# A change to a kernel

A Trainium2 kernel in raw Bass. Each change is traced through the code before it is run; then its result is given, and at the end why.

## The inputs

From the reference program:

~~~python
D_MODEL = 1024
BATCH = 1
SEQ = 512
DEPTH = 1
DEC_BATCH = 8
DEC_SEQ = 4
PAST_LEN = 1024
PAGE_SIZE = 128
GLA_HEADS = 4
GLA_DK = 64
GLA_DV = 128
GLA_GATE_RANK = 16
GLA_TAU = 16.0
GLA_CHUNK = 16
GLA_WIDTH = GLA_HEADS * GLA_DV
NSA_HEADS = 8
NSA_KV_GROUPS = 2
NSA_REP = NSA_HEADS // NSA_KV_GROUPS
NSA_DH = 64
NSA_WIDTH = NSA_HEADS * NSA_DH
KV_WIDTH = NSA_KV_GROUPS * NSA_DH
CMP_STRIDE = 16
CMP_LEN = 2 * CMP_STRIDE
SEL_BLOCK = 64
SEL_PER = SEL_BLOCK // CMP_STRIDE
SEL_TOP_N = 16
WINDOW = 512
Q_BLOCK = 64
D_FF = 2816
CONV_W = 3
RMS_EPS = 1e-6
BIG = 1e30
IN_SIZES = (GLA_HEADS * GLA_DK, GLA_HEADS * GLA_DK, GLA_WIDTH, GLA_GATE_RANK, GLA_WIDTH,
            NSA_WIDTH, KV_WIDTH, KV_WIDTH, KV_WIDTH, KV_WIDTH, KV_WIDTH, KV_WIDTH, 3 * NSA_HEADS)
D_IN = sum(IN_SIZES)
kernel_name = "hymba_gla_nsa_convffn_step"
~~~

The reference program's inputs, by name, type and shape:

~~~text
x_prompt: float32 [1, 512, 1024]
x_sample: float32 [8, 4, 1024]
cache_kv: float32 [1, 80, 128, 4, 2, 64]
cache_win: float32 [1, 8, 512, 2, 2, 64]
state_gla: float32 [1, 8, 4, 64, 128]
state_conv: float32 [1, 8, 2, 2816]
page_table: int32 [8, 8]
c_prompt: float32 [1, 1024]
c_sample: float32 [8, 1024]
norm1: float32 [1, 1024]
norm2: float32 [1, 1024]
w_ada: float32 [1, 1024, 6144]
b_ada: float32 [1, 6144]
w_in: float32 [1, 1024, 2856]
w_gla_a: float32 [1, 16, 256]
b_gla_a: float32 [1, 256]
gla_norm: float32 [1, 512]
q_norm: float32 [1, 64]
kc_norm: float32 [1, 64]
ks_norm: float32 [1, 64]
kw_norm: float32 [1, 64]
w_ck: float32 [1, 32, 64, 64]
w_cv: float32 [1, 32, 64, 64]
nsa_norm: float32 [1, 512]
w_out: float32 [1, 1024, 1024]
w_up: float32 [1, 1024, 2816]
w_gate: float32 [1, 1024, 2816]
conv_w: float32 [1, 3, 2816]
conv_b: float32 [1, 2816]
w_down: float32 [1, 2816, 1024]
~~~

## The kernel

This version passes the check below. Parts that the changes do not touch are left out, as marked.

~~~python
from contextlib import ExitStack
import numpy as np
import concourse.bass as bass
from concourse import mybir
F32 = mybir.dt.float32
I32 = mybir.dt.int32
F32R = mybir.dt.float32r
ALU = mybir.AluOpType
ACT = mybir.ActivationFunctionType
AX = mybir.AxisListType
P = 128
D = 1024
KD = D // P
SEQ = 512
NB = 8
TS = 4
NS = NB * TS
# ... lines 18 to 21 left out
QT = SEQ // P
# ... lines 23 to 40 left out
DF = 2816
FT = DF // P
EPS = 1e-6
BIG = 1e30
SEQS = 1 + NB
# ... lines 46 to 76 left out
    at, cols = 0, {}
# ... lines 78 to 126 left out
class Steps:
    def __init__(self, eng, sem):
        self.eng, self.sem, self.base, self.n, self.i, self.per = eng, sem, 0, 0, None, 0
    def mark(self, ins):
        ins.then_inc(self.sem, 1)
        self.n += 1
    def settle(self):
        at = self.base + self.n
        self.eng.wait_ge(self.sem, at if self.i is None else self.i * self.per + at)
    def link(self, ins):
        self.mark(ins)
# ... lines 138 to 143 left out
def hybrid_layer(nc, A, out, cst):
    scr_gate = nc.dram_tensor("scr_gate", (2, G * R, TS, 3, PAIRS), F32, kind="Internal").ap()
    scr_o = nc.dram_tensor("scr_o", (NB, G, R, TS, DH), F32, kind="Internal").ap()
    with ExitStack() as ctx:
        def sb(name, shape, dt=F32):
            return ctx.enter_context(nc.sbuf_tensor(name, shape, dt))
        def sem(name):
            return ctx.enter_context(nc.semaphore(name))
        ctx.enter_context(nc.allow_non_contiguous_dma(reason="small gathers of gates and scalars"))
        twin = [ctx.enter_context(nc.psum_tensor(f"bank{n}", [P, 2, 512], F32)) for n in ("01", "23", "47", "56")]
        bank = [twin[n][:, h, :] for n, h in ((0, 0), (0, 1), (1, 0), (1, 1), (2, 0), (3, 0), (3, 1), (2, 1))]
        wide = twin[3]
        span = [b[:, :, :].rearrange("p h n -> p (h n)")[:, 512 - HALF:512 - HALF + TOK] for b in twin]
        shapes = {
            "feat": [P, KD, TOK],
# ... lines 159 to 161 left out
            "qk": [P, R + 4, TOK],
# ... lines 163 to 165 left out
        with ExitStack() as scope:
            feat, ring, z, gr, qk, room, cs = [scope.enter_context(nc.sbuf_tensor(n, sh, F32)) for n, sh in shapes.items()]
        same_place = {n: sb(n + "_r", sh, F32R) for n, sh in shapes.items()}
        qT, kT = qk[:, 0:R, :], qk[:, R:R + 4, :]
# ... lines 170 to 173 left out
        mod = sb("mod", [P, 6 * KD, SEQS])
        gain = sb("gain", [P, KD, SEQS])
        cols = sb("cols", [P, 74])
        conv = sb("conv", [P, FT, 20])
# ... lines 178 to 185 left out
        def at(a, *shape, rows=P):
            n = 1
            for s in shape:
                n *= s
            v = room[0:rows, a:a + n]
            if len(shape) == 2:
                return v.rearrange("p (a b) -> p a b", b=shape[1])
            if len(shape) == 3:
                return v.rearrange("p (a b c) -> p a b c", b=shape[1], c=shape[2])
            return v
        def const(name, rows=P):
            return cs[0:rows, CC[name][0]:CC[name][1]]
        def spread(ap, n):
            return ap.unsqueeze(len(ap.shape)).to_broadcast(list(ap.shape) + [n])
        def among(ap, n):
            return ap.unsqueeze(1).to_broadcast([ap.shape[0], n] + list(ap.shape[1:]))
        def per_seq(ap):
            return ap.rearrange("p (b t) -> p b t", t=TS) if len(ap.shape) == 2 \
                else ap.rearrange("p k (b t) -> p k b t", t=TS)
        ident, eps = const("ident"), const("eps")
        zf = z[:, :, :].rearrange("p a b -> p (a b)")
        cond, cexp = at(0, P, rows=SEQS * KD), at(1024, P, rows=SEQS * KD)
        frows = at(2048, DF, rows=20)
        rows = at(9984, P, rows=74)
        xn, junk = at(4864, TILES, D), at(10112, D)
        kgain = at(13856, 2, DH)
        silu = at(3584, H, TOK)
        arow = [at(n, 512) for n in (1408, 256, 1408, 18608)]
        qn = at(14000, TILES, G * R * DH)
        sqj = at(2560, 768)
        gqk = at(3328, 4, TOK)
        gaT = at(5504, TOK, rows=16)
        la, lt = at(6048, TILES, 256), at(7328, TILES, 256)
# ... lines 219 to 225 left out
        oTs, attS = at(8320, H, NS), at(8448, H, NS, rows=NS)
        S = at(0, 2, DV)
        att, kdT, kdsT, utmp = at(256, 2, 2, P), at(768, 2, P), at(1024, 2, P, rows=NS), at(1280, DV)
        s0 = at(16560, NB, 2, DV)
        vm = [at(6048, 4, H * DV, rows=NS), at(9696, 4, H * DV, rows=NS)]
        wga, bga = at(11264, 256, rows=16), at(11520, 256, rows=1)
# ... lines 232 to 243 left out
        sc = [z[:, n, Z_Q:Z_Q + SEQ] for n in range(4)] + [feat[:, n, 0:SEQ] for n in range(4)]
# ... lines 245 to 247 left out
        dsel, dwin = at(7168, PAST + NS, rows=PR), at(8224, WIN + NS, rows=PR)
        dpt = at(8768, 15, PR)
        kraw, dksq, dkrs, dkcn, dvT = [at(9728 + 126 * n, 2, NCS) for n in range(5)]
        dvc = at(10360, 2, P, rows=NCS)
        qbd = at(10616, 2, G, R * TS)
        pc, pg, pb = [at(10688 + 64 * n, NCS, rows=PR) for n in range(3)]
        pb = pb[:, 0:14]
        peq = at(10832, 14, rows=PR)
        drop = at(10848, NSEL, rows=PR)
        dsm = at(10864, 20, rows=PR)
        dacc = at(10888, PAIRS * P, rows=PR)
        gdec = at(13464, 3, PAIRS, rows=PR)
        act = at(0, FT, TOK)
        yT = cv = zf[:, 0:2 * TOK].rearrange("p (a b) -> p a b", a=2)
        cin = zf[:, 1088:1088 + 2 * NB * 6].rearrange("p (a b) -> p a b", a=2)
        utail = zf[:, 1184:1184 + FT * 18].rearrange("p (f c) -> p f c", c=18)
        ustage = cs[0:18, LATE:LATE + DF]
        def act_high(k):
# ... lines 266 to 269 left out
            if k < 20:
                return at(FT * TOK, 3, TOK)[:, k - 17, :]
            return cs[:, LATE + DF + (k - 20) * TOK:LATE + DF + (k - 19) * TOK]
# ... lines 273 to 275 left out
        feat_f, qk_f = feat[:, :, :].rearrange("p a b -> p (a b)"), qk[:, :, :].rearrange("p a b -> p (a b)")
        PARTS = [(0, KD), (KD, 2 * KD), (2 * KD, FT)]
# ... lines 278 to 285 left out
            c = k // KD
            low, high = down_part(s, c)
            w = slice((k - PARTS[c][0]) * P, (k - PARTS[c][0] + 1) * P)
            return low[:, w], high[:, w]
        ld_cond, ld_rows, ld_const, ld_consts, ld_x, ld_frows, ld_small = map(
            sem, ("ld_cond", "ld_rows", "ld_const", "ld_consts", "ld_x", "ld_frows", "ld_small"))
        ld_place = [sem(f"ld_place{n}") for n in range(4)]
# ... lines 293 to 299 stand in the diff
            sem, ("qsq_ok", "qss_ok", "qrs_ok", "qn_ok", "q_t", "qT_ok", "k_t", "kT_ok", "kv_ok"))
        gexp_ok, gate_ok = map(sem, ("gexp_ok", "gate_ok"))
        la_out, la_ok, lal_ok, lag_ok, b_out, dl_ok, ex_ok, glaq_ok = map(
            sem, ("la_out", "la_ok", "lal_ok", "lag_ok", "b_out", "dl_ok", "ex_ok", "glaq_ok"))
        dec_ok, keyc_ok, att_out, att_ok, o_out, o_ok = map(
            sem, ("dec_ok", "keyc_ok", "att_out", "att_ok", "o_out", "o_ok"))
        ld_s0, vm_ok, sg_out, sg_ok = map(sem, ("ld_s0", "vm_ok", "sg_out", "sg_ok"))
        gla_over, ld_wk, ld_wv = map(sem, ("gla_over", "ld_wk", "ld_wv"))
        bd_zero = [sem("bd_zero_k"), sem("bd_zero_v")]
        st, st_y = sem("st"), sem("st_y")
        st_gla, st_gate = sem("st_gla"), sem("st_gate")
        cmp_pe, cmp_dve, cmp_act = map(sem, ("cmp_pe", "cmp_dve", "cmp_act"))
        cs_out, cs_ok, ce_ok, cp_ok, cpt_out, cpt_ok = map(
            sem, ("cs_out", "cs_ok", "ce_ok", "cp_ok", "cpt_out", "cpt_ok"))
        hb_free, hb_ok, s_out, s_ok, e_ok, f_ok, t_out, ta_ok, td_ok = map(
            sem, ("hb_free", "hb_ok", "s_out", "s_ok", "e_ok", "f_ok", "t_out", "ta_ok", "td_ok"))
        pv_out, op_out, osq_ok, ov_ok, ss_out, orr_ok, mg_t, ones_ok = map(
            sem, ("pv_out", "op_out", "osq_ok", "ov_ok", "ss_out", "orr_ok", "mg_t", "ones_ok"))
        ld_k, ld_kw, v_free, passed = [sem("ld_k0"), sem("ld_k1")], sem("ld_kw"), sem("v_free"), sem("passed")
        ld_v, dt_out, dt_act, dq_ok = map(sem, ("ld_v", "dt_out", "dt_act", "dq_ok"))
        da_pe, da_dve, da_act = map(sem, ("da_pe", "da_dve", "da_act"))
        st_o, ld_o = map(sem, ("st_o", "ld_o"))
        mx_act, mx_dve, mx_t, mx_ok = map(sem, ("mx_act", "mx_dve", "mx_t", "mx_ok"))
        gs_ok, init_ok = sem("gs_ok"), sem("init_ok")
        ld_w = [sem(f"ld_w{k}") for k in range(2)]
        ld_u = [[sem(f"ld_u{k}{j}") for j in range(2)] for k in range(2)]
        ld_d = [[sem(f"ld_d{k}{c}") for c in range(3)] for k in range(2)]
        w_high_ok, w_split, u_high_ok, u_split, d_high_ok, d_split = map(
            sem, ("w_high_ok", "w_split", "u_high_ok", "u_split", "d_high_ok", "d_split"))
        fh_ok, fl_ok, ah_ok, al_ok = map(sem, ("fh_ok", "fl_ok", "ah_ok", "al_ok"))
        y_ok, res_ok, a_ok = [[sem(f"{n}_ok{k}") for k in range(2)] for n in ("y", "res", "a")]
        y_out, yt_out = map(sem, ("y_out", "yt_out"))
        u_out, cv_ok, cvd_ok, gel_ok = map(sem, ("u_out", "cv_ok", "cvd_ok", "gel_ok"))
        ut_t, ut_ok = sem("ut_t"), sem("ut_ok")
        dve_steps, act_steps = sem("dve_steps"), sem("act_steps")
# ... lines 335 to 340 left out
        def pt_home(u):
            r, br, t, g = ATT[u]
            first = pt[br][g][:, t * P:(t + 1) * P]
            return bass.AP(tensor=first.tensor, offset=first.offset, ap=[first.ap[0], [384, t + 1], [1, P]])
        DONE = []
        done_a = done_u = done_s = 0
        for n, item in enumerate(STREAM):
            mine = [u for u in UNITS if u[1] == n]
# ... lines 349 to 354 stand in the diff
            return arow[(0 if m < 4 else 2) + m % 2]
        def stream_slot(n):
            p = PLACE[n]
            return ring[:, p, :] if p < 2 else zf[:, (p - 2) * SLOT:(p - 1) * SLOT]
        def loaded(n):
            return ld_place[PLACE[n]], 16 * PLACE[:n + 1].count(PLACE[n])
        def unit_bank(n):
# ... lines 362 to 381 left out
        def _(sp):
# ... lines 383 to 386 left out
            sp.dma_start(cond[0:KD, :], A["c_prompt"].rearrange("s (k p) -> (s k) p", p=P)).then_inc(ld_cond, 16)
            sp.dma_start(cond[KD:SEQS * KD, :], A["c_sample"].rearrange("s (k p) -> (s k) p", p=P)).then_inc(ld_cond, 16)
            sp.dma_start(cs[:, 0:FIRST], cst[:, 0:FIRST]).then_inc(ld_const, 16)
            for name, first, n in (("norm1", 0, 8), ("norm2", 8, 8), ("b_ada", 16, 48), ("gla_norm", 66, 4)):
                sp.dma_start(rows[first:first + n, :],
                             A[name].rearrange("l (k p) -> (l k) p", p=P)).then_inc(ld_rows, 16)
            for name, row in (("kc_norm", 64), ("q_norm", 65)):
                for g in range(G):
                    sp.dma_start(rows[row:row + 1, g * DH:(g + 1) * DH], A[name]).then_inc(ld_rows, 16)
            nsa_rows = A["nsa_norm"].rearrange("l (g r d) -> (l r) g d", g=G, r=R)
            for g in range(G):
                sp.dma_start(rows[70:74, g * DH:(g + 1) * DH], nsa_rows[:, g, :]).then_inc(ld_rows, 16)
            w_ada = A["w_ada"].rearrange("l (k p) n -> (l p) k n", p=P)
            w_in = A["w_in"].rearrange("l (k p) n -> (l p) k n", p=P)
            for n, item in enumerate(STREAM):
                former = [m for m in range(n) if PLACE[m] == PLACE[n]]
                if former:
                    sp.wait_ge(*DONE[former[-1]])
                c0, width = (item[1] * 512, 512) if item[0] == "a" else item[1:]
                sp.dma_start(stream_slot(n)[:, 0:KD * width].rearrange("p (k n) -> p k n", k=KD),
                             (w_ada if item[0] == "a" else w_in)[:, :, c0:c0 + width]).then_inc(loaded(n)[0], 16)
# ... lines 408 to 419 stand in the diff
                    sp.dma_start(frows[19:20, :], A["conv_b"]).then_inc(ld_frows, 16)
                    sp.dma_start(wga[:, :], A["w_gla_a"][0]).then_inc(ld_small, 16)
                    sp.dma_start(bga[:, :], A["b_gla_a"]).then_inc(ld_small, 16)
                    for j, name in enumerate(("ks_norm", "kw_norm")):
                        sp.dma_start(kgain[:, j, :], A[name][0].partition_broadcast(P)).then_inc(ld_small, 16)
                    sp.dma_start(table[:, :],
                                 A["page_table"].rearrange("b n -> (b n)").unsqueeze(0)).then_inc(ld_small, 16)
                    sp.dma_start(cs[:, FIRST:CW], cst[:, FIRST:CW]).then_inc(ld_consts, 16)
            for kv, name, done, ld in ((1, "w_cv", DONE[-2], ld_wv), (0, "w_ck", DONE[-1], ld_wk)):
                sp.wait_ge(*done)
                for g in range(G):
                    sp.dma_start(wc[kv][g * DH:(g + 1) * DH, :, g * DH:(g + 1) * DH],
                                 A[name][0].rearrange("j d e -> d j e")).then_inc(ld, 16)
# ... lines 433 to 436 left out
            cache = A["cache_kv"].rearrange("l n p a g d -> (l n) p (a g d)")
            window = A["cache_win"].rearrange("l b (t p) a g d -> (l b) p t (a g d)", p=P)
            def page_numbers(i, s):
                return [sp.value_load(table[0:1, bass.ds(i * 2 * PAGES + (s * PAGES + n), 1)],
                                      min_val=0, max_val=A["cache_kv"].shape[1] - 1) for n in range(PAGES)]
# ... lines 442 to 470 left out
            w_out = A["w_out"][0]
            sp.wait_ge(da_pe, 8 * (PAIRS - 1) + 3)
            primed(sp, v_free, PAIRS)
            sp.dma_start(x[:, 0:QT, :], A["x_prompt"].rearrange("b (t p) d -> (b p) t d", p=P)).then_inc(ld_x, 16)
            sp.dma_start(x[0:NS, QT, :], A["x_sample"].rearrange("b t d -> (b t) d")).then_inc(ld_x, 16)
# ... lines 476 to 486 left out
            w_ug = [A[n][0].rearrange("(k p) n -> p k n", p=P) for n in ("w_up", "w_gate")]
            for n in range(FT):
# ... lines 489 to 492 left out
            w_down = A["w_down"][0].rearrange("(k p) n -> p k n", p=P)
            y_p, y_s = out[0].rearrange("b (t p) d -> (b p) t d", p=P), out[1].rearrange("b t d -> (b t) d")
            def load_down(n):
                for c, (k0, k1) in enumerate(PARTS):
                    if n == 0:
                        sp.wait_ge(u_out, 2 * (FT - 2) + c + 1)
                    elif n == 1:
                        sp.wait_ge(u_out, 2 * FT)
# ... lines 501 to 517 left out
                store_result(n)
            sp.wait_ge(st, 16 * 12)
            sp.wait_ge(st_y, 16 * (2 + 2 * KD))
            sp.wait_ge(st_gla, 32)
            sp.wait_ge(st_gate, 16 * NB)
            sp.wait_ge(st_o, GD + 16 * 2 * NB)
            for s in (ld_cond, ld_const, ld_consts):
                sp.wait_ge(s, 16)
# ... lines 526 to 531 stand in the diff
            pool.wait_ge(o_ok, 2 * QT)
            for b in range(NB // 2):
                pool.tensor_scalar(vm[0][:, b, :], z[0:NS, QT, 0:H * DV], const("seqmask", NS)[:, b:b + 1], None,
                                   ALU.mult).then_inc(vm_ok, 1)
            pool.wait_ge(sg_out, 2)
            for b in range(NB // 2):
                pool.tensor_scalar(vm[1][:, b, :], z[0:NS, QT, 0:H * DV],
                                   const("seqmask", NS)[:, NB // 2 + b:NB // 2 + b + 1], None,
# ... lines 540 to 589 left out
            for k in range(5, KD):
                pool.wait_ge(fh_ok, 9 + k + 1)
                pool.tensor_tensor(rounded(feat[:, k, 0:SEQ]), feat[:, k, 0:SEQ], high_part(qk[:, k, 0:SEQ]),
                                   ALU.subtract).then_inc(fl_ok, 1)
            for n in range(1, FT):
# ... lines 595 to 598 left out
                    pool.wait_ge(d_high_ok, 3 * n + c + 1)
                    pool.tensor_tensor(rounded(low), low, high_part(high), ALU.subtract).then_inc(d_split, 1)
        @block.tensor
        def _(pe):
            def flip(dst, src, n=P):
                return pe.transpose(dst, src, ident[0:n, 0:n])
            pe.wait_ge(ld_const, 16)
            pe.wait_ge(ld_rows, 16 * 10)
# ... lines 607 to 620 stand in the diff
            def ada_group(m):
                n = STREAM.index(("a", m))
                pe.wait_ge(*loaded(n))
                w = stream_slot(n)[:, 0:KD * 512].rearrange("p (k n) -> p k n", k=KD)
                if m == 4:
                    pe.wait_ge(unit_act, EARLY // 2)
                    pe.wait_ge(unit_dve, EARLY // 2)
                if m >= 2:
                    pe.wait_ge(mod_ok, m - 1)
                for k in range(KD):
                    band = slice((k % 4) * BAND, (k % 4 + 1) * BAND)
                    last = pe.matmul(ada_bank(m)[band, :], cT[:, k, :], w[:, k, :],
                                     start=(k < 4), stop=(k >= 4), skip_group_check=True)
                last.then_inc(ada_out, 1)
            def ada_flip(m):
                pe.wait_ge(ada_row, m + 1)
                for e in range(4):
                    last = pe.matmul(ada_bank(m)[:, e * SEQS:(e + 1) * SEQS], ada_rows(m)[:, e * P:(e + 1) * P],
                                     const("fold"), start=True, stop=True)
                last.then_inc(ada_t, 1)
            def unit_product(u):
# ... lines 642 to 648 left out
                if kind == "t":
                    t = dst[1]
                    for k in range(KD):
                        last = pe.matmul(b[0:ROWS[t], 0:width], feat[:, k, t * P:t * P + ROWS[t]],
                                         w[:, k, 0:width], start=(k == 0), stop=(k == KD - 1))
                else:
                    for k in range(KD):
                        last = pe.matmul(b[0:width, :], w[:, k, c0:c0 + width], feat[:, k, 0:SEQ],
                                         start=(k == 0), stop=(k == KD - 1))
# ... lines 658 to 663 stand in the diff
                                             w[:, k, c0:c0 + width], feat[:, k, SEQ:TOK],
# ... lines 665 to 683 stand in the diff
            pe.wait_ge(ld_small, 80)
            pe.wait_ge(samp_ok, 2)
            pe.wait_ge(ld_consts, 16)
            for t in range(TILES):
                dst = bank[4 + t // 2][0:ROWS[t], (t % 2) * 256:(t % 2 + 1) * 256]
                pe.matmul(dst, gaT[:, t * P:t * P + ROWS[t]], wga[:, :], start=True, stop=False)
                last = pe.matmul(dst, const("tri", 1)[:, 0:ROWS[t]], bga[:, :], start=False, stop=True)
            last.then_inc(la_out, 1)
            unit_product(EARLY)
            unit_product(EARLY + 1)
            ada_group(4)
# ... lines 695 to 704 left out
            ada_flip(4)
            ada_group(5)
            pe.wait_ge(glaq_ok, 1)
            for step in range(2 * QT):
# ... lines 709 to 715 left out
                flip(bank[4][:, 2 * P:3 * P], keyc[u][:, NCH - 1, :]).then_inc(att_out, 1)
                if step in (1, 3):
                    ada_flip(5 + step // 2)
                    ada_group(6 + step // 2)
                unit_product(EARLY + 4 + step)
                if step == 5:
                    ada_flip(7)
                    ada_group(8)
# ... lines 724 to 743 left out
            for p in range(2):
                last = flip(bank[6][0:NS, p * P:(p + 1) * P], kds[:, p, :])
# ... lines 746 to 760 left out
            for h in range(H):
                last = flip(bank[6][0:NS, h * P:(h + 1) * P], oTs[:, h, :])
# ... lines 763 to 773 left out
            for m in range(9, 12):
                ada_flip(m - 1)
                ada_group(m)
            ada_flip(11)
# ... lines 778 to 781 left out
            for r in range(R):
                for t in range(QT):
                    last = flip(bank[4 + r][:, t * P:(t + 1) * P], qn[:, t, r * P:(r + 1) * P])
                last.then_inc(q_t, 1)
            for r in range(R):
                last = flip(bank[0][:, r * NS:(r + 1) * NS], qn[0:NS, QT, r * P:(r + 1) * P], NS)
            last.then_inc(q_t, 1)
            pe.wait_ge(kv_ok, 1)
            for j, c in enumerate((Z_KC, Z_VC, Z_KS, Z_KW)):
                pe.wait_ge(qT_ok, j + 1)
                for t in range(QT):
                    last = flip(bank[4 + j][:, t * P:(t + 1) * P], z[:, t, c:c + P])
                last.then_inc(k_t, 1)
            for j, c in enumerate((Z_KS, Z_KW)):
                last = flip(bank[1][:, j * NS:(j + 1) * NS], z[0:NS, QT, c:c + P], NS)
# ... lines 797 to 799 left out
            pe.wait_ge(mod_ok, 12)
# ... lines 801 to 808 left out
            flip(bank[7][:, 0:P], vrep.rearrange("p a b -> p (a b)")).then_inc(cmp_pe, 1)
# ... lines 810 to 822 left out
            for t in range(QT):
# ... lines 824 to 829 left out
                for g in range(G):
                    last = flip(bank[4 + u][:, g * P:(g + 1) * P],
# ... lines 832 to 842 left out
            def weights(n):
                for u in (2 * n, 2 * n + 1):
# ... lines 845 to 848 left out
                    for k in range(t + 1):
                        last = flip(bank[4 + u % 2][:, k * P:(k + 1) * P], sc[u % 8][:, k * P:(k + 1) * P])
# ... lines 851 to 889 left out
            for k, n in enumerate((2, 3, 5, 6)):
                for t in range(QT):
                    last = flip(bank[n][:, t * P:(t + 1) * P], z[:, t, k * P:(k + 1) * P])
                last.then_inc(mg_t, 1)
            def piece(i, v):
# ... lines 895 to 901 left out
                for q in range(4):
                    src = kwin[:, q, :] if w == 6 else kpage[:, (w // 3) * 4 + q, (w % 3) * P:(w % 3 + 1) * P]
                    last = flip(bank[v % 2][:, q * P:(q + 1) * P], src)
                last.then_inc(dt_out, 1)
            def sample_turn(i, following):
# ... lines 907 to 932 left out
                for s in range(2):
                    last = flip(bank[3][0:NCS, s * P:(s + 1) * P], dvT[:, s, :])
# ... lines 935 to 952 left out
                for k, src in enumerate(srcs):
                    last = flip(wide[0:src.shape[-1], k // 8, (k % 8) * PR:(k % 8 + 1) * PR], src, PR)
# ... lines 955 to 973 left out
            pe.wait_ge(mx_ok, H)
# ... lines 975 to 979 left out
            for k in range(KD):
                last = flip(bank[7][:, k * NS:(k + 1) * NS], z[0:NS, QT, k * P:(k + 1) * P], NS)
            last.then_inc(mx_t, 1)
            def split_product(dst, high, low, x_high, x_low, first, last):
                pe.matmul(dst, rounded(high), rounded(x_high), start=first, stop=False)
                pe.matmul(dst, rounded(high), rounded(x_low), start=False, stop=False)
                return pe.matmul(dst, rounded(low), rounded(x_high), start=False, stop=last)
            def product(first, n, halfway):
                m, s = KD * first + n, n % 2
                if not first:
                    primed(pe, w_split, n + 1)
                behind(pe, y_ok[s], KD * first + 2 * (n // 2))
                for half in (slice(0, HALF), slice(HALF, TOK)):
                    if half.start:
                        halfway()
                    for k in range(FT if first else KD):
                        if first and n == 0 and half.start == 0:
                            pe.wait_ge(al_ok, k + 1)
                        if first and half.start == 0 and k % KD == 0:
                            pe.wait_ge(d_split, 3 * n + k // KD + 1)
                        if first:
                            (low, high), x_high, x_low = down_tile(s, k), act_high(k), act[:, k]
                        else:
                            w = slice(k * P, (k + 1) * P)
                            high, low, x_high, x_low = w_high[s][:, w], w_low[s][:, w], qk[:, k], feat[:, k]
                        last = split_product(span[s][:, half], high, low, x_high[:, half], x_low[:, half],
                                             k == 0, k == (FT if first else KD) - 1)
                last.then_inc(y_out, 1)
            def result_flips(first, n):
                s = n % 2
                pe.wait_ge(y_ok[s], KD * first + 2 * (n // 2) + 2)
                behind(pe, res_ok[s], KD * first + 2 * (n // 2))
                for t in range(QT):
                    flip(bank[4 + s][:, t * P:(t + 1) * P], yT[:, s, t * P:(t + 1) * P])
                flip(bank[6 + s][0:NS, 0:P], yT[:, s, SEQ:TOK]).then_inc(yt_out, 1)
            def tail_flips(a, b):
                for f in range(a, b):
                    if f == 4 * QT:
                        pe.wait_ge(ut_ok, 2)
                    last = flip(bank[4 + (f // 4) % 4][0:18, (f % 4) * P:(f % 4 + 1) * P], utail[:, f, :])
                    if f % 4 == 3 or f == FT - 1:
                        last.then_inc(ut_t, 1)
            pe.wait_ge(fl_ok, 9)
            for n in range(KD):
                product(0, n, lambda: result_flips(0, n - 1) if n else None)
            result_flips(0, KD - 1)
# ... lines 1026 to 1031 stand in the diff
                behind(pe, a_ok[s], n // 2)
                for j in range(2):
                    pe.wait_ge(u_split, 2 * n + j + 1)
                    for half in (slice(0, HALF), slice(HALF, TOK)):
                        for k in range(KD):
                            w = slice(k * P, (k + 1) * P)
                            last = split_product(span[2 * s + j][:, half], u_high[s][j][:, w], u_low[s][j][:, w],
                                                 qk[:, k, half], feat[:, k, half], k == 0, k == KD - 1)
                    last.then_inc(u_out, 1)
            pe.wait_ge(a_ok[0], FT // 2)
            def tails():
                pe.wait_ge(a_ok[1], FT // 2)
                pe.wait_ge(gel_ok, FT)
                tail_flips(0, 4 * QT)
            product(1, 0, tails)
            tail_flips(4 * QT, FT)
# ... lines 1048 to 1052 left out
        def _(act_eng):
            a = act_eng
            steps = Steps(a, act_steps)
            def root(dst, src, scale):
                steps.link(a.activation(dst, src, ACT.Ln, bias=eps[0:src.shape[0]], scale=scale))
                return a.activation(dst, dst, ACT.Exp, scale=-0.5)
            a.wait_ge(ld_cond, 32)
            a.activation(cexp, cond, ACT.Exp, scale=-1.0).then_inc(cexp_ok, 1)
            a.wait_ge(ld_const, 16)
            def norm_roots(turn):
                for t in range(TILES):
# ... lines 1064 to 1072 stand in the diff
                a.activation(home, unit_bank(n)[0:home.shape[0], 0:home.shape[-1]], ACT.Copy).then_inc(unit_act, 1)
            for n in range(0, EARLY, 2):
                unit_out_of_bank(n)
            a.wait_ge(la_ok, 2)
            for rows_, tiles in ((P, slice(0, QT)), (NS, slice(QT, TILES))):
                v = lt[0:rows_, tiles, :]
                steps.link(a.activation(v, la[0:rows_, tiles, :], ACT.Abs))
                steps.link(a.activation(v, v, ACT.Exp, scale=-1.0))
                a.activation(v, v, ACT.Ln, bias=1.0).then_inc(lal_ok, 1)
# ... lines 1082 to 1084 left out
            for dst, src, sign in ((qe, qe, 1.0), (qg, bT, 1.0), (kes, tail, -1.0), (kds, kds, 1.0),
                                   (ebl, bT[:, :, P - 1:SEQ:P], 1.0), (efac, efac, 1.0),
                                   (ebs, tail[:, :, TS - 1::TS], 1.0)):
                last = a.activation(dst, src, ACT.Exp, scale=sign)
            last.then_inc(ex_ok, 1)
            a.wait_ge(glaq_ok, 1)
            def decays(step):
# ... lines 1092 to 1094 left out
                for c in range(NCH):
                    n = (c + 1) * CH
                    last = a.activation(decay[u][:, c, 0:n], bT[:, p, t * P:t * P + n], ACT.Exp,
                                        bias=ref[:, p, t, c:c + 1], scale=-1.0)
# ... lines 1099 to 1121 left out
            a.activation(gates[:, 0:QT, :], z[:, 0:QT, Z_NG:ZW], ACT.Exp, scale=-1.0)
            a.activation(gates[0:NS, QT, :], z[0:NS, QT, Z_NG:ZW], ACT.Exp, scale=-1.0).then_inc(gexp_ok, 1)
            for r in range(R):
                a.wait_ge(q_t, r + 1)
                a.activation(qT[:, r, 0:SEQ], bank[4 + r][:, :], ACT.Copy, scale=qgain[:, 0:1]).then_inc(qT_ok, 1)
            a.wait_ge(q_t, R + 1)
            a.activation(qT[:, :, SEQ:TOK], bank[0][:, 0:R * NS].rearrange("p (r n) -> p r n", r=R), ACT.Copy,
                         scale=qgain[:, 0:1]).then_inc(qT_ok, 1)
            a.activation(silu, gr[:, :, :], ACT.Exp, scale=-1.0).then_inc(mx_act, 1)
# ... lines 1131 to 1145 left out
            def expo(n):
                for u in (2 * n, 2 * n + 1):
# ... lines 1148 to 1151 left out
                    a.activation(sc[u % 8][:, 0:w], sc[u % 8][:, 0:w], ACT.Exp, bias=smn[:, u % 8:u % 8 + 1],
                                 scale=-1.0, accum_out=srs[:, u % 8:u % 8 + 1]).then_inc(e_ok, 1)
# ... lines 1154 to 1166 left out
            expo(0)
            for n in range(NU // 2):
                if n + 1 < NU // 2:
                    expo(n + 1)
                transposed(n)
                if n % 8 == 2 and n >= 8:
                    out_squares(n // 8 - 1)
            out_squares(R - 1)
# ... lines 1175 to 1186 stand in the diff
                a.activation(piece_home(v // 7, v % 7), bank[v % 2][:, :], ACT.Copy).then_inc(dt_act, 1)
            def sample_turn(i, following):
                def pieces(lo, hi):
                    if following:
                        for v in range(lo, hi):
                            piece(i + 1, v)
                a.wait_ge(da_pe, i * 8 + 4)
                root(dkrs, bank[2][:, 0:2 * NCS].rearrange("p (s n) -> p s n", s=2), 1.0 / DH).then_inc(da_act, 1)
                pieces(0, 2)
                primed(a, da_dve, i * 10 + 6)
                a.activation(pc, pc, ACT.Exp, bias=dsm[:, 0:1], scale=-1.0, accum_out=dsm[:, 1:2]).then_inc(da_act, 1)
                pieces(2, 14)
                primed(a, da_dve, i * 10 + 8)
                a.activation(dsel, dsel, ACT.Exp, bias=dsm[:, 2:3], scale=-1.0, accum_out=dsm[:, 4:5])
                a.activation(dwin, dwin, ACT.Exp, bias=dsm[:, 3:4], scale=-1.0, accum_out=dsm[:, 5:6]).then_inc(da_act, 1)
# ... lines 1202 to 1223 left out
                a.wait_ge(ld_w[n % 2], 48 * (n // 2 + 1))
                behind(a, y_out, n - 1)
                a.activation(rounded(w_high[n % 2]), w_raw[n % 2], ACT.Copy).then_inc(w_high_ok, 1)
            def rounded_up(n):
                for j in range(2):
                    a.wait_ge(ld_u[n % 2][j], 16 * (n // 2 + 1))
                    a.activation(rounded(u_high[n % 2][j]), u_low[n % 2][j], ACT.Copy).then_inc(u_high_ok, 1)
            rounded_up(0)
# ... lines 1232 to 1237 stand in the diff
                up = span[2 * s]
                taps = conv[:, n, :]
                inp = cin[:, s, :].rearrange("p (b c) -> p b c", c=6)
                a.wait_ge(u_out, 2 * n + 1)
                behind(a, a_ok[s], n // 2)
                steps.mark(a.activation(inp[:, :, 2:6], per_seq(up[:, SEQ:TOK]), ACT.Copy))
                steps.mark(a.activation(inp[:, :, 0:2], taps[:, 0:16].rearrange("p (b c) -> p b c", c=2), ACT.Copy))
                a.activation(utail[:, n, 0:2], up[:, SEQ - 2:SEQ], ACT.Copy)
                a.activation(cv[:, s, :], up, ACT.Identity, bias=taps[:, 19:20],
                             scale=taps[:, 18:19]).then_inc(cv_ok, 1)
# ... lines 1248 to 1259 left out
            for n in range(FT):
                if n + 1 < FT:
# ... lines 1262 to 1266 left out
            rounded_act(FT - 1)
# ... lines 1268 to 1270 left out
        def _(v):
# ... lines 1272 to 1288 left out
            def norm_rows(turn):
                v.wait_ge(rstd_ok, turn + 1)
                for t in range(TILES):
                    m = ROWS[t]
                    v.tensor_scalar(xn[0:m, t, :], x[0:m, t, :], nss[0:m, t:t + 1], None, ALU.mult).then_inc(xn_ok, 1)
            def norm(turn):
                first = 3 * KD * turn
                v.wait_ge(mod_ok, 4 if turn == 0 else 12)
# ... lines 1297 to 1311 stand in the diff
                v.tensor_copy(ada_rows(m), ada_bank(m)[:, :]).then_inc(ada_row, 1)
            def mod_group(m):
                v.wait_ge(ada_t, m + 1)
                v.tensor_tensor(mod[:, 4 * m:4 * m + 4, :],
                                ada_bank(m)[:, 0:4 * SEQS].rearrange("p (e c) -> p e c", c=SEQS),
                                spread(cols[:, 16 + 4 * m:20 + 4 * m], SEQS), ALU.add).then_inc(mod_ok, 1)
            def unit_out_of_bank(n):
                home = unit_home(UNITS[n])
                v.wait_ge(unit_out, n + 1)
                v.tensor_copy(home, unit_bank(n)[0:home.shape[0], 0:home.shape[-1]]).then_inc(unit_dve, 1)
            ada_row_out(0)
            norm_rows(0)
            for m in range(1, 4):
                ada_row_out(m)
# ... lines 1326 to 1335 stand in the diff
                                  bank[7][:, 0:4 * NS].rearrange("p (j n) -> p j n", j=4)).then_inc(samp_ok, 1)
                if n == 9:
                    v.wait_ge(samp_out, 2)
                    v.tensor_copy(gaT[:, SEQ:TOK], bank[6][0:16, 0:NS])
                    v.tensor_copy(gr[:, :, SEQ:TOK],
                                  bank[6][:, NS:5 * NS].rearrange("p (j n) -> p j n", j=4)).then_inc(samp_ok, 1)
            v.wait_ge(la_out, 1)
# ... lines 1343 to 1509 left out
            def block_weights(t):
# ... lines 1511 to 1515 left out
                bias = const("cbias")[:, t * 256:(t + 1) * 256].rearrange("p (h n) -> p h n", n=32)
                for g in range(G):
                    last = v.tensor_tensor(s[:, g * R:(g + 1) * R, :],
                                           bank[u + 2 * g][:, 0:P].rearrange("p (h n) -> p h n", n=32),
                                           bias[:, g * R:(g + 1) * R, :], ALU.add)
# ... lines 1521 to 1565 left out
            def out_columns(r):
                v.wait_ge(pv_out, 2 * r + 2)
                v.tensor_scalar(feat[:, H + r, 0:SEQ], bank[6 + r % 2][:, :], cols[:, 70 + r:71 + r], None,
# ... lines 1569 to 1578 left out
            for k, n in enumerate((2, 3, 5, 6)):
                v.wait_ge(mg_t, k + 1)
                v.tensor_tensor(feat[:, k, 0:SEQ], bank[n][:, :], gr[:, k, 0:SEQ], ALU.mult).then_inc(mx_ok, 1)
            v.wait_ge(orr_ok, 1)
            v.wait_ge(ov_ok, R)
            for r in range(R):
                v.tensor_tensor(feat[:, H + r, 0:SEQ], feat[:, H + r, 0:SEQ], orr, ALU.mult).then_inc(mx_ok, 1)
# ... lines 1586 to 1654 left out
            def feature_rest(turn, first, tiles):
                for k in range(first, min(tiles, KD)):
                    v.wait_ge(fh_ok, 9 * turn + k + 1)
                    v.tensor_tensor(rounded(feat[:, k, 0:SEQ]), feat[:, k, 0:SEQ], high_part(qk[:, k, 0:SEQ]),
                                    ALU.subtract).then_inc(fl_ok, 1)
            def sample_rest(turn):
                v.wait_ge(fh_ok, 9 * turn + 9)
                v.tensor_tensor(rounded(feat[:, :, SEQ:TOK]), feat[:, :, SEQ:TOK], high_part(qk[:, :, SEQ:TOK]),
# ... lines 1663 to 1675 left out
            v.tensor_tensor(feat[:, 0:H, SEQ:TOK], tail[:, 0:H, :], gr[:, :, SEQ:TOK], ALU.mult).then_inc(mx_ok, 1)
            v.tensor_tensor(feat[:, H:KD, SEQ:TOK], tail[:, H:KD, :], spread(cols[:, 66 + H:66 + KD], NS),
                            ALU.mult).then_inc(mx_ok, 1)
            def residual(first):
                gate = (2 + 3 * first) * KD
                for n in range(KD):
                    s, done = n % 2, KD * first + n
                    v.wait_ge(y_out, done + 1)
                    behind(v, yt_out, done - 1)
                    m = mod[:, gate + n, :]
                    v.tensor_scalar(yT[:, s, 0:SEQ], span[s][:, 0:SEQ], m[:, 0:1], None, ALU.mult).then_inc(y_ok[s], 1)
                    v.tensor_tensor(per_seq(yT[:, s, SEQ:TOK]), per_seq(span[s][:, SEQ:TOK]),
                                    spread(m[:, 1:SEQS], TS), ALU.mult).then_inc(y_ok[s], 1)
                    v.wait_ge(yt_out, done + 1)
                    col = slice(n * P, (n + 1) * P)
                    xp = x[:, 0:QT, col]
                    v.tensor_tensor(xp, bank[4 + s][:, :].rearrange("p (t c) -> p t c", t=QT), xp,
                                    ALU.add).then_inc(res_ok[s], 1)
                    xs = x[0:NS, QT, col]
                    v.tensor_tensor(xs, bank[6 + s][0:NS, 0:P], xs, ALU.add).then_inc(res_ok[s], 1)
            v.wait_ge(ld_x, 64)
            v.wait_ge(st, 16 * 12)
            sample_rest(0)
            residual(0)
            norm_rows(1)
            norm(1)
            feature_rest(1, 0, 5)
            sample_rest(1)
            def act_rest(n):
                v.wait_ge(ah_ok, n + 1)
                v.tensor_tensor(rounded(act[:, n, :]), act[:, n, :], high_part(act_high(n)), ALU.subtract).then_inc(al_ok, 1)
            for n in range(FT):
                s = n % 2
                up = span[2 * s]
                taps = conv[:, n, :]
# ... lines 1711 to 1727 left out
            act_rest(FT - 1)
            for b in range(6):
                v.wait_ge(ut_t, b + 1)
                n = min(512, DF - b * 512)
                v.tensor_copy(ustage[:, b * 512:b * 512 + n], bank[4 + b % 4][0:18, 0:n]).then_inc(ut_ok, 1)
            residual(1)
_INS = ['x_prompt', 'x_sample', 'cache_kv', 'cache_win', 'state_gla', 'state_conv', 'page_table', 'c_prompt',
# ... lines 1735 to 1737 left out
_OUTS = [(1, SEQ, D), (NB, TS, D), (1, 1, SEQ, 4, G, DH), (1, NB, TS, 4, G, DH), (1, 1, WIN, 2, G, DH),
         (1, NB, WIN, 2, G, DH), (1, 1, H, DK, DV), (1, NB, H, DK, DV), (1, 1, 2, DF), (1, NB, 2, DF)]
# ... lines 1740 to 1754 left out
~~~

## The check

Each version is built for the chip and then run in the instruction-level simulator with its race detector on. The run must end, and the outputs must be finite and agree with the reference within bounds. A version can fail by a data race, a semaphore race, a deadlock, NaN or inf, wrong values, a read of memory that it has not written, or a refusal by the build. The simulator fills memory that was never written with NaN and refuses most reads of bytes that still belong to an earlier tile.

## Change 1, to the kernel above

~~~diff
--- before.py
+++ after.py
@@ -293,7 +293,7 @@
         cols_t, cols_ok, cexp_ok, csil_ok, cT_t, cT_ok, conv_t, conv_ok = map(
             sem, ("cols_t", "cols_ok", "cexp_ok", "csil_ok", "cT_t", "cT_ok", "conv_t", "conv_ok"))
         ada_out, ada_row, ada_t, mod_ok = map(sem, ("ada_out", "ada_row", "ada_t", "mod_ok"))
-        rstd_ok, xn_ok, xn_t, feat_ok = map(sem, ("rstd_ok", "xn_ok", "xn_t", "feat_ok"))
+        rstd_ok, xn_ok, xn_t, feat_ok, fe_ok = map(sem, ("rstd_ok", "xn_ok", "xn_t", "feat_ok", "fe_ok"))
         unit_out, unit_act, unit_dve, samp_out, samp_ok = map(
             sem, ("unit_out", "unit_act", "unit_dve", "samp_out", "samp_ok"))
         qsq_ok, qss_ok, qrs_ok, qn_ok, q_t, qT_ok, k_t, kT_ok, kv_ok = map(
@@ -349,6 +349,10 @@
             done_a, done_u = done_a + (item[0] == "a"), done_u + len(mine)
             done_s += bool(mine) and mine[0][0] == "f"
             DONE.append((ada_out, done_a) if not mine else (samp_out, done_s) if mine[0][0] == "f" else (unit_out, done_u))
+        def norm_bank(k):
+            return bank[(0, 1, 2, 3, 7, 4, 5, 0)[k]]
+        def normed(turn, k):
+            return (fe_ok, 4 * turn + k // 2 + 1) if k % 2 else (feat_ok, 6 * turn + k // 2 + 1)
         def ada_bank(m):
             return bank[(4 if m < 4 else 2) + m % 2]
         def ada_rows(m):
@@ -408,12 +412,7 @@
                 if n == 6:
                     sp.wait_ge(xn_ok, TILES)
                     sp.dma_start(s0, A["state_gla"].rearrange("l b (p hh) d e -> (l hh d) b p e", p=2)).then_inc(ld_s0, 16)
-                if n == 1:
-                    sp.dma_start(x[:, 0:QT, :],
-                                 A["x_prompt"].rearrange("b (t p) d -> (b p) t d", p=P)).then_inc(ld_x, 16)
-                    sp.dma_start(x[0:NS, QT, :],
-                                 A["x_sample"].rearrange("b t d -> (b t) d")).then_inc(ld_x, 16)
-                if n == 3:
+                if n == 5:
                     sp.dma_start(frows[0:16, :],
                                  A["state_conv"].rearrange("l b k f -> (l b k) f")).then_inc(ld_frows, 16)
                     sp.dma_start(frows[16:19, :], A["conv_w"][0]).then_inc(ld_frows, 16)
@@ -526,6 +525,9 @@
         @block.gpsimd
         def _(pool):
             kv_p, kv_s, win_p, win_s = out[2], out[3], out[4], out[5]
+            pool.dma_start(x[:, 0:QT, :], A["x_prompt"].rearrange("b (t p) d -> (b p) t d", p=P)).then_inc(ld_x, 16)
+            pool.dma_start(x[0:NS, QT, :], A["x_sample"].rearrange("b t d -> (b t) d")).then_inc(ld_x, 16)
+            pool.wait_ge(feat_ok, 6)
             pool.dma_start(win_s[0, :, 0:WIN - TS].rearrange("b k a g d -> b (k a g d)"),
                            A["cache_win"][0, :, TS:WIN].rearrange("b k a g d -> b (k a g d)")).then_inc(st, 16)
             pool.wait_ge(ld_consts, 16)
@@ -607,14 +609,18 @@
             flip(bank[0][:, 0:74], rows, 74).then_inc(cols_t, 1)
             pe.wait_ge(csil_ok, 1)
             flip(bank[1][:, 0:KD * SEQS], cexp, KD * SEQS).then_inc(cT_t, 1)
+            def norm_columns(turn, first, last):
+                for k in range(first, last):
+                    if k == 5 or k == 6:
+                        pe.wait_ge(mod_ok, k - 2)
+                    if k == 7:
+                        pe.wait_ge(*normed(turn, 0))
+                    for t in range(QT):
+                        ins = flip(norm_bank(k)[:, t * P:(t + 1) * P], xn[:, t, k * P:(k + 1) * P])
+                    ins.then_inc(xn_t, 1)
             def norm_transposes(turn):
                 pe.wait_ge(xn_ok, TILES * (turn + 1))
-                for k in range(KD):
-                    if k >= 4:
-                        pe.wait_ge(feat_ok, 10 * turn + k - 3)
-                    for t in range(QT):
-                        last = flip(bank[k % 4][:, t * P:(t + 1) * P], xn[:, t, k * P:(k + 1) * P])
-                    last.then_inc(xn_t, 1)
+                norm_columns(turn, 0, 5)
                 for k in range(KD):
                     last = flip(bank[6][:, k * NS:(k + 1) * NS], xn[0:NS, QT, k * P:(k + 1) * P], NS)
                 last.then_inc(xn_t, 1)
@@ -658,6 +664,7 @@
                 last.then_inc(unit_out, 1)
                 if kind == "f" and UNITS[u + 1][1] != n:
                     pe.wait_ge(conv_ok, 1)
+                    pe.wait_ge(feat_ok, 6)
                     for j, (_, _, _, c0, width) in enumerate([m for m in UNITS if m[1] == n]):
                         for k in range(KD):
                             last = pe.matmul((bank[7] if item[1] == 0 else bank[6])[0:width, j * NS:(j + 1) * NS],
@@ -665,19 +672,24 @@
                                              start=(k == 0), stop=(k == KD - 1))
                     last.then_inc(samp_out, 1)
             pe.wait_ge(cT_ok, 1)
-            for m in range(4):
+            ada_group(0)
+            ada_group(1)
+            ada_flip(0)
+            norm_transposes(0)
+            for m in (2, 3):
                 ada_group(m)
-                if m:
-                    ada_flip(m - 1)
+                ada_flip(m - 1)
             ada_flip(3)
-            norm_transposes(0)
-            pe.wait_ge(ld_frows, 48)
-            for f in range(FT):
-                last = flip(bank[7][:, f * 20:(f + 1) * 20], frows[:, f * P:(f + 1) * P], 20)
-            last.then_inc(conv_t, 1)
-            pe.wait_ge(feat_ok, 10)
+            norm_columns(0, 5, KD)
+            for k in range(KD):
+                pe.wait_ge(*normed(0, k))
             for u in range(EARLY):
                 unit_product(u)
+                if u == 2:
+                    pe.wait_ge(ld_frows, 48)
+                    for f in range(FT):
+                        last = flip(bank[7][:, f * 20:(f + 1) * 20], frows[:, f * P:(f + 1) * P], 20)
+                    last.then_inc(conv_t, 1)
             pe.wait_ge(unit_act, EARLY // 2)
             pe.wait_ge(unit_dve, EARLY // 2)
             pe.wait_ge(mod_ok, 4)
@@ -1026,6 +1038,7 @@
             pe.wait_ge(res_ok[0], KD)
             pe.wait_ge(res_ok[1], KD)
             norm_transposes(1)
+            norm_columns(1, 5, KD)
             pe.wait_ge(fl_ok, 18)
             for n in range(FT):
                 s = n % 2
@@ -1064,9 +1077,17 @@
                     m = ROWS[t]
                     steps.link(a.activation(junk[0:m], x[0:m, t, :], ACT.Square, accum_out=nss[0:m, t:t + 1]))
                 root(nss[:, :], nss[:, :], 1.0 / D).then_inc(rstd_ok, 1)
+            def norm(turn):
+                first = 3 * KD * turn
+                a.wait_ge(feat_ok, 6 * turn + 1)
+                for k in range(1, KD, 2):
+                    a.wait_ge(xn_t, 9 * turn + k + 1 + (k > 4))
+                    a.activation(feat[:, k, 0:SEQ], norm_bank(k)[:, :], ACT.Identity, bias=mod[:, first + k, 0:1],
+                                 scale=gain[:, k, 0:1]).then_inc(fe_ok, 1)
             a.wait_ge(ld_x, 32)
             a.wait_ge(init_ok, 1)
             norm_roots(0)
+            norm(0)
             def unit_out_of_bank(n):
                 home = unit_home(UNITS[n])
                 a.wait_ge(unit_out, n + 1)
@@ -1175,12 +1196,11 @@
             a.wait_ge(ss_out, 1)
             root(orr, bank[4][:, :], 1.0 / (G * R * DH)).then_inc(orr_ok, 1)
             def rounded_features(turn, first, last):
-                ready, n = ((mx_ok, 0), (feat_ok, 10))[turn]
                 for k in range(first, min(last, KD)):
-                    a.wait_ge(ready, n + k + 1)
+                    a.wait_ge(*(normed(1, k) if turn else (mx_ok, k + 1)))
                     a.activation(rounded(qk[:, k, 0:SEQ]), feat[:, k, 0:SEQ], ACT.Copy).then_inc(fh_ok, 1)
                 if last > KD:
-                    a.wait_ge(ready, n + KD + 2)
+                    a.wait_ge(*((feat_ok, 12) if turn else (mx_ok, KD + 2)))
                     a.activation(rounded(qk[:, :, SEQ:TOK]), feat[:, :, SEQ:TOK], ACT.Copy).then_inc(fh_ok, 1)
             def piece(i, v):
                 primed(a, dt_out, i * 14 + (v + 8))
@@ -1232,6 +1252,7 @@
             a.wait_ge(res_ok[0], KD)
             a.wait_ge(res_ok[1], KD)
             norm_roots(1)
+            norm(1)
             rounded_features(1, 0, KD + 1)
             def convolution(n):
                 s = n % 2
@@ -1297,15 +1318,15 @@
                 link(v.scalar_tensor_tensor(out=gain[:, :, :], in0=mod[:, first + KD:first + 2 * KD, :], scalar=1.0,
                                             in1=spread(cols[:, KD * turn:KD * (turn + 1)], SEQS),
                                             op0=ALU.add, op1=ALU.mult))
-                for k in range(KD):
-                    v.wait_ge(xn_t, 9 * turn + k + 1)
-                    v.tensor_scalar(feat[:, k, 0:SEQ], bank[k % 4][:, :], gain[:, k, 0:1], mod[:, first + k, 0:1],
+                for k in range(0, KD, 2):
+                    v.wait_ge(xn_t, 9 * turn + k + 1 + (k > 4))
+                    v.tensor_scalar(feat[:, k, 0:SEQ], norm_bank(k)[:, :], gain[:, k, 0:1], mod[:, first + k, 0:1],
                                     ALU.mult, ALU.add).then_inc(feat_ok, 1)
-                v.wait_ge(xn_t, 9 * turn + 9)
+                v.wait_ge(xn_t, 9 * turn + 6)
                 src = bank[6][:, 0:KD * NS].rearrange("p (k b t) -> p k b t", k=KD, t=TS)
                 dst = per_seq(feat[:, :, SEQ:TOK])
                 v.tensor_tensor(dst, src, spread(gain[:, :, 1:SEQS], TS), ALU.mult).then_inc(feat_ok, 1)
-                v.wait_ge(feat_ok, 10 * turn + 9)
+                v.wait_ge(feat_ok, 6 * turn + 5)
                 v.tensor_tensor(dst, dst, spread(mod[:, first:first + KD, 1:SEQS], TS), ALU.add).then_inc(feat_ok, 1)
             def ada_row_out(m):
                 v.wait_ge(ada_out, m + 1)
@@ -1326,10 +1347,11 @@
                 mod_group(m - 1)
             mod_group(3)
             norm(0)
-            v.wait_ge(conv_t, 1)
-            v.tensor_copy(conv[:, :, :], bank[7][:, 0:FT * 20].rearrange("p (f c) -> p f c", c=20)).then_inc(conv_ok, 1)
             for n in range(1, EARLY, 2):
                 unit_out_of_bank(n)
+                if n == 1:
+                    v.wait_ge(conv_t, 1)
+                    v.tensor_copy(conv[:, :, :], bank[7][:, 0:FT * 20].rearrange("p (f c) -> p f c", c=20)).then_inc(conv_ok, 1)
                 if n == 3:
                     v.wait_ge(samp_out, 1)
                     v.tensor_copy(gqk[:, :, SEQ:TOK],
~~~

### Trace

1. Hunks in order.
- A new semaphore `fe_ok` is added.
- `norm_bank(k)` maps k = 0..7 to banks 0,1,2,3,7,4,5,0. `normed` gives the pair to wait on.
- SP: the x loads leave item 1, and the `frows`/small loads move from item 3 to item 5.
- Pool: issues the x loads first, then waits `feat_ok` 6 before the window copy.
- PE: `norm_columns` is added and `norm_transposes` does k = 0..4 plus samples. A `feat_ok` 6 wait precedes the sample products. The start is reordered, and the conv flips (`frows` into bank 7) move to after unit 2.
- PE turn 1: `norm_columns(1, 5, KD)` is added.
- ACT: `norm` handles odd k, and `rounded_features` waits through `normed`.
- DVE: `norm` handles even k with new counts, and the conv copy moves to after unit 1.

2. Do the `xn_t` counts match? PE increments for k = 0..4 (1..5), samples (6), then k = 5, 6, 7 (7, 8, 9). The readers wait for `9 * turn + k + 1 + (k > 4)`: k=0 gives 1, k=4 gives 5, k=5 gives 7, k=7 gives 9. The sample reader waits for `9 * turn + 6`. Turn 1 adds 9. All agree.

3. `feat_ok` gains four increments for k = 0,2,4,6, then the sample multiply (5) and the sample add (6). The wait `6 * turn + 5` precedes the add. `fe_ok` gains four per turn. `normed(1, 7)` is `fe_ok` 8, and `normed(1, 6)` is `feat_ok` 10. The sample wait in `rounded_features` is 12. These are exact.

4. Can the new PE start stall? `ada_group(0)` and `ada_group(1)` use banks 4 and 5. `ada_flip(0)` needs `ada_row` 1, which DVE gives after `ada_out` 1. `norm_transposes(0)` needs `xn_ok` TILES, from `norm_rows(0)`, which follows `ada_row_out(0)` and needs `rstd_ok` from ACT. ACT needs `ld_x` 32, now from Pool, whose first two instructions are those DMAs. DVE then takes `ada_row_out(1)` (`ada_out` 2, already given) and `mod_group(0)` (`ada_t` 1, given). `ada_group(2)` waits `mod_ok` 1. Groups 2 and 3 follow alike, so no cycle appears.

5. PSUM reuse in turn 0. k=5 writes bank 4 after `mod_ok` 3, so `mod_group(2)` has read it. k=6 writes bank 5 after `mod_ok` 4. k=7 writes bank 0 after `feat_ok` 1, the read of k=0. The first writes of banks 0 and 1 follow `cT_ok` and the DVE's `xn_ok`; the copy out of bank 0 stands in omitted lines. Before the units, PE waits on all eight `normed(0, k)`, so the norm reads of banks 0..5 and 7 are over. Bank 6 samples are covered by `feat_ok` 6 before the sample products. Whether an early unit uses bank 6 is in omitted `unit_bank` lines.

6. ACT's `norm(0)` reads `mod` and `gain`, written by DVE. `feat_ok` 1 comes from the DVE instruction that itself follows the linked gain write and the `mod_ok` 4 wait. The `Identity` activation reads one PSUM bank and writes feat in SBUF with [P,1] bias and scale, which is legal. DVE and ACT work on different banks except bank 0, which ACT reads for k=7 after `feat_ok` 1, DVE's read of k=0, so this closes.

7. Can the moved conv block deadlock? The first sample group serves `gqk`: DVE at n == 3 waits `samp_out` 1 and copies four groups of `NS` columns from bank 7. So units 0..3 are its members, and `pe.wait_ge(conv_ok, 1)` is met inside `unit_product(3)`. The flips and `conv_t` come after u == 2, before that. DVE waits `conv_t` after evacuating unit 1, and PE reaches it after product 2. Order holds. Bank 7 was released by `normed(0, 4)`, since k=4 is even and gives `feat_ok` 3.

8. What memory do the moved flips read, and who else writes it meanwhile? The source is `frows = at(2048, DF, rows=20)`: room columns 2048 to 4864, partitions 0..19. Another view is `gqk = at(3328, 4, TOK)`: columns 3328 to 5504 on 128 partitions. They share columns 3328 to 4864. By row, gqk[0] prompt part is 3328..3840, gqk[1] is 3872..4384, gqk[2] is 4416..4928 and gqk[3] starts at 4960.

9. Is gqk written during that interval? The first projection item has `item[1] == 0` (bank 7), i.e. the q and k columns of the GLA, 512 wide, four units. Their sample columns go to `gqk[:, :, SEQ:TOK]`; their prompt columns go to `unit_home`, whose body is omitted, but the prompt halves of the same four projections must complete that buffer. ACT evacuates unit 0 on `unit_out` 1 and DVE evacuates unit 1 on `unit_out` 2. PE gives both before it enters the conv block under `u == 2`.

10. First trips by hand. PE finishes product 0 and `unit_out` is 1. ACT, past `norm(0)`, copies bank to gqk[0], columns 3328..3840. PE finishes product 1, and DVE copies to gqk[1], columns 3872..4384. PE finishes product 2, waits `ld_frows` 48, and flips f = 0..21 from `frows[:, f*128:(f+1)*128]`. Flip f = 10 reads columns 3328..3456, and f = 15 reads 3968..4096. These are the columns ACT and DVE write. The only waits are `ld_frows` 48 on PE and `unit_out` on the writers, and neither orders a flip before a copy.

11. Could something else order them? In the old code the flips stood before unit 0 in the PE stream, so a copy gated by `unit_out` came after every read of `frows`. Now `unit_out_of_bank` waits only for its product, and `conv_t` is waited on by DVE only after its unit 1 copy. ACT never waits for it. The DMA into `frows`, issued at item 5, is likewise unordered with those copies, as neither SP's wait nor the copies name the other. So write/write and write/read pairs both lack an order. Where the copy lands first, conv taps for tiles 10 onward become q/k values; where the DMA lands later, q/k on partitions 0..19 are lost.

12. Turn 1 briefly: `res_ok` waits for both slots free banks 4..7 before the transposes. k=5 and 6 wait on `mod_ok` 3 and 4, long met, and k=7 waits `feat_ok` 7. Pool's later window copy waits `feat_ok` 6, which needs nothing from Pool but the two x loads issued before that wait. These close.

13. Weighing: counts, banks and progress hold on the printed lines. The overlap of `frows` with `gqk`, its reads moved behind units 0..2, is unordered on every schedule. The race detector should meet it before any comparison of values. The remaining doubt is the omitted `unit_home`. The forecast is a data race on those room columns.

Verdict before the run: it fails with a data race (chance of passing: 5 in 100).

### Result

The version failed with a data race.

~~~text
RaceCondition: Single-core race (core 0)
WRITE(room) without proper synchronization with prior op WRITE(room) that updates ld_frows to 16, but this WRITE only waited on ld_frows >= 0. The prior op is SDMA packets on HWDGE queue of SP (qSPDynamicHW) engines 0,1,2,3,4,5,6,7,8,9,10,11,12,13,14,15 (#19 on engine 0).
Prior Instruction I-77 :  SP DMACopy out=[dt.float32@room_set+2048:[[19120, 16], [1, 2816]]] in=[dt.float32@in_state_conv_dram_set:[[2816, 16], [1, 2816]]] queue=qSPDynamicHW mode=Copy oob_is_err=True cce_op=AluOpType.bypass single_packet=False ant_dge_precooked=True  update:S[ld_frows]+=16
Current Instruction I-7774 : ACT Activation wait:S[unit_out]>=1 out=[dt.float32@room_set+3328:[[19120, 128], [1, 512]]] in=[dt.float32@bank01_set:[[1024, 128], [1, 512]], 0, 1, 0] func=ActivationFunctionType.Copy  update:S[unit_act]++1
~~~

## Trying a fix

Step 11 found it. I-77 is the `frows` load at room+2048, rows 2816 wide; I-7774 is ACT's unit 0 copy to room+3328, waiting only `unit_out` 1. PE must wait `ld_frows` 48 and flip `frows` before unit 0, restoring one order for both engines' copies.

~~~diff
--- before.py
+++ after.py
@@ -684,11 +684,10 @@
             for k in range(KD):
                 pe.wait_ge(*normed(0, k))
+            pe.wait_ge(ld_frows, 48)
+            for f in range(FT):
+                last = flip(bank[7][:, f * 20:(f + 1) * 20], frows[:, f * P:(f + 1) * P], 20)
+            last.then_inc(conv_t, 1)
             for u in range(EARLY):
                 unit_product(u)
-                if u == 2:
-                    pe.wait_ge(ld_frows, 48)
-                    for f in range(FT):
-                        last = flip(bank[7][:, f * 20:(f + 1) * 20], frows[:, f * P:(f + 1) * P], 20)
-                    last.then_inc(conv_t, 1)
             pe.wait_ge(unit_act, EARLY // 2)
             pe.wait_ge(unit_dve, EARLY // 2)
~~~

Every `unit_out` now follows the load and all flips in PE order, covering ACT's and DVE's copies. Bank 7 is free after `normed(0, 4)`, and `conv_ok` still guards its sample products. The earlier wait could deadlock only if item 5 needed a projection; the message shows its load issued before unit 0's copy, so likely it needs only an early `ada_out`. The left-out places and `x` overlays remain the main risk. Chance of passing: 86 in 100.

The patched version stopped with an error in the simulator.

~~~text
RuntimeError: Attempt to update semaphore #104 ld_x but it's being used by a software dma
~~~

### A second try, on top of the first

The run no longer reports the `frows` race; that fault is gone, and a second one it hid now shows. The message names `ld_x`: a software DMA uses it, and something else tries to update it. Change 1 moved the two early `x` loads to Pool, whose DMAs are software-generated, with `.then_inc(ld_x, 16)` each. After `primed(sp, v_free, PAIRS)`, SP still reloads `x` with two hardware-queue DMAs that raise the same `ld_x` from 32 to 64 for DVE's `v.wait_ge(ld_x, 64)`. The repair must separate the kinds. SP's own `ld_rows` ends its first use at 16 * 10, where PE waits. SP's reload follows its `da_pe` wait, hence PE's wait, so two more loads bring it safely to 16 * 12, with no added semaphore. The Pool loads stay.

~~~diff
--- before.py
+++ after.py
@@ -471,6 +471,6 @@
             sp.wait_ge(da_pe, 8 * (PAIRS - 1) + 3)
             primed(sp, v_free, PAIRS)
-            sp.dma_start(x[:, 0:QT, :], A["x_prompt"].rearrange("b (t p) d -> (b p) t d", p=P)).then_inc(ld_x, 16)
-            sp.dma_start(x[0:NS, QT, :], A["x_sample"].rearrange("b t d -> (b t) d")).then_inc(ld_x, 16)
+            sp.dma_start(x[:, 0:QT, :], A["x_prompt"].rearrange("b (t p) d -> (b p) t d", p=P)).then_inc(ld_rows, 16)
+            sp.dma_start(x[0:NS, QT, :], A["x_sample"].rearrange("b t d -> (b t) d")).then_inc(ld_rows, 16)
             with sp.Fori(0, KD // 2) as i:
                 for s in range(2):
@@ -1715,5 +1715,5 @@
                     xs = x[0:NS, QT, col]
                     v.tensor_tensor(xs, bank[6 + s][0:NS, 0:P], xs, ALU.add).then_inc(res_ok[s], 1)
-            v.wait_ge(ld_x, 64)
+            v.wait_ge(ld_rows, 16 * 12)
             v.wait_ge(st, 16 * 12)
             sample_rest(0)
~~~

Pool alone now raises `ld_x`, to the 32 that ACT waits for, and SP alone raises `ld_rows`: ten loads, then two, giving the 192 that DVE awaits. The later increments follow PE's wait for 160, so no semaphore race should arise. A left-out wait for `ld_x` at 64 would deadlock, and turn 1's new ACT and PE order may not have been exercised yet; neither seems likely. Chance of passing: 82 in 100.

The patched version passed the check.

The run confirms that the patched version passes; it was not run on a chip. Both faults are cured. The flips return before `unit_product(0)`, which gives up their place behind units 0 to 2; the item 5 load and the Pool loads stay. A home for `frows` outside `gqk` could have kept the flips after unit 2. That item 5 needs only an early `ada_out`, and that no omitted line uses `ld_rows` or `ld_x` otherwise, were guesses at left-out lines.

## Why change 1 failed

The deciding rule comes from the code and the message: a write to bytes that an earlier hardware-queue DMA writes needs a wait that implies that DMA write is complete. The Trainium skill's page "DMA: Bandwidth & Descriptors" adds that data is known to have landed only at the full increment. Before the change the flips stood ahead of `unit_product(0)`, so each `unit_out` implied both the load and its reads. The load's move to item 5 makes it later but does not create the missing order.

The second fault has its own rule, taken from the simulator's refusal: a semaphore that a software DMA raises may not also be updated by a hardware-queue DMA. The message does not name the other updater; the code points to SP's reload of `x`, and the pass after only its semaphore was changed bears this out. Before the change SP issued both pairs of `x` loads, so `ld_x` had one kind of updater.

A chip would be harmed by the first fault too (not run): a late load overwrites q/k values, or the early copy corrupts the rows that the flips read. What a chip would do with the second fault is not shown by these runs.

The trace in hindsight. Steps 8 to 11 decided the race, and their numbers hold on a recount. Step 11's write/write pair is the one reported.

Step 9 rested on the omitted `unit_home`; the message settles it for unit 0. Step 10's home for unit 1 is still inferred. Step 5 left open whether an early unit uses bank 6, and the pass of the patched version reports no conflict there.

The trace missed the second fault. Step 4 counted `ld_x` to 32 from Pool and did not look at SP's later reload of `x`, which raised the same semaphore. The first run stopped at the race before it could show this.

To carry over. When a buffer's load wait and reads are moved past other work on one engine, list every view that overlaps its bytes and check that each later writer's wait still implies the load and the reads. When a DMA moves to another engine, list every other updater of its semaphore.
